# A change to a kernel

A Trainium2 kernel in raw Bass. Each change is traced through the code before it is run; then its result is given, and at the end why.

## The inputs

From the reference program:

~~~python
D_MODEL = 1024
BATCH = 1
SEQ = 1024
DEPTH = 1
CHUNK = 64
HEAD_DIM = 64
NORM_EPS = 1e-6
SB_HEADS = 4
SB_BLOCK = 128
SWA_HEADS = 4
SWA_KV_HEADS = 2
SWA_GROUP = SWA_HEADS // SWA_KV_HEADS
SWA_WINDOW = 128
SWA_WINDOW_CHUNKS = SWA_WINDOW // CHUNK
GLA_HEADS = 4
GLA_DK = 64
GLA_DV = 128
GLA_GATE_RANK = 16
GLA_GATE_TAU = 16.0
SB_W = SB_HEADS * HEAD_DIM
SWA_QW = SWA_HEADS * HEAD_DIM
SWA_KVW = SWA_KV_HEADS * HEAD_DIM
GLA_KW = GLA_HEADS * GLA_DK
GLA_VW = GLA_HEADS * GLA_DV
MIX_W = SB_W + SWA_QW + GLA_VW
IN_SPLITS = (SB_W, SB_W, SB_W, SWA_QW, SWA_KVW, SWA_KVW, GLA_KW, GLA_KW, GLA_VW, GLA_VW, GLA_GATE_RANK)
IN_W = sum(IN_SPLITS)
PEER_HEADS = 8
PEER_KEYS = 128
PEER_EXPERTS = PEER_KEYS * PEER_KEYS
PEER_DQ = 256
PEER_TOPK = 16
PEER_TOKEN_BLOCK = 128
kernel_name = "hybrid_sb_swa_gla_peer_trunk"
F32 = jnp.float32
_drawn_inputs = setup_inputs
def setup_inputs(seed: int = 0) -> dict:
    key = jax.random.key(seed)
    ks = jax.random.split(key, 20)
    n = jax.random.normal
    L, D = DEPTH, D_MODEL
    return {
        "x": n(ks[0], (BATCH, SEQ, D), F32),
        "c": n(ks[1], (BATCH, D), F32),
        "w_ada": n(ks[2], (L, D, 6 * D), F32) * (0.3 * D ** -0.5),
        "b_ada": n(ks[3], (L, 6 * D), F32) * 0.01,
        "g_norm_mix": 1.0 + 0.02 * n(ks[4], (L, D), F32),
        "w_in": n(ks[5], (L, D, IN_W), F32) * D ** -0.5,
        "g_q": 1.0 + 0.02 * n(ks[6], (L, HEAD_DIM), F32),
        "g_k": 1.0 + 0.02 * n(ks[7], (L, HEAD_DIM), F32),
        "sinks": 0.5 * n(ks[8], (L, SWA_HEADS), F32),
        "w_gla_a": n(ks[9], (L, GLA_GATE_RANK, GLA_KW), F32) * GLA_GATE_RANK ** -0.5,
        "b_gla_a": 0.01 * n(ks[10], (L, GLA_KW), F32),
        "g_mix_out": 1.0 + 0.02 * n(ks[11], (L, MIX_W), F32),
        "w_out": n(ks[12], (L, MIX_W, D), F32) * MIX_W ** -0.5,
        "g_norm_ffn": 1.0 + 0.02 * n(ks[13], (L, D), F32),
        "w_peer_q": n(ks[14], (L, D, PEER_HEADS * PEER_DQ), F32) * D ** -0.5,
        "peer_keys": n(ks[15], (L, 2, PEER_KEYS, PEER_DQ // 2), F32) * (PEER_DQ // 2) ** -0.5,
        "peer_u": n(ks[16], (L, PEER_EXPERTS, D), F32) * D ** -0.5,
        "peer_v": n(ks[17], (L, PEER_EXPERTS, D), F32),
    }
def setup_inputs(seed=0):
    import zlib
    import numpy as np
    out = dict(_drawn_inputs(seed))
    spreads = {}
    factors = {'b_ada': 3.414,
     'g_norm_mix': 6.988,
     'g_q': 8.0,
     'g_k': 8.0,
     'sinks': 8.0,
     'w_gla_a': 3.623,
     'b_gla_a': 64.0,
     'g_mix_out': 21.594,
     'g_norm_ffn': 26.198}
    for name, (base, spread) in spreads.items():
        noise = np.random.default_rng([zlib.crc32(name.encode()), seed]).standard_normal(out[name].shape)
        drawn = base * np.exp(spread * noise) if base else spread * noise
        out[name] = __import__('jax').numpy.asarray(drawn.astype(out[name].dtype))
    for name, factor in factors.items():
        out[name] = (out[name] * factor).astype(out[name].dtype)
    return out
~~~

## The kernel

This version passes the check below. Parts that the changes do not touch are left out, as marked.

~~~python
from contextlib import ExitStack
import numpy as np
import concourse.bass as bass
from concourse import mybir
F32 = mybir.dt.float32
F32R = mybir.dt.float32r
U32 = mybir.dt.uint32
ALU = mybir.AluOpType
ACT = mybir.ActivationFunctionType
AX = mybir.AxisListType
LINE = 512
P = 128
T = 1024
NT = T // P
D = 1024
KD = D // P
HALF = 512
EPS = 1e-6
HD = 64
H = 4
DV = 128
CHUNK = 64
NC = T // CHUNK
RANK = 16
TAU = 16.0
# ... lines 26 to 28 left out
NEG = -1.0e30
# ... lines 30 to 33 left out
TM_SBV, TM_SWQ, TM_SWK, TM_SWV, TM_GV, TM_GG = 0, 256, 512, 640, 768, 1280
QKG = 6
SWA_ORDER = (0, 2, 1, 3)
NA = 4
NB_TILES = NT - NA
TA = NA * P
TBD = NB_TILES * P
PICKS = P * NA
class Steps:
    def __init__(self, eng, sem):
        self.eng, self.sem, self.n = eng, sem, 0
    def link(self, ins):
        self.n += 1
        ins.then_inc(self.sem, 1)
        self.eng.wait_ge(self.sem, self.n)
TAKEN = []
def recycle(nc):
    nc.clear_and_free_semaphores(list(TAKEN))
    TAKEN.clear()
    nc.all_engine_barrier()
EXP_AND_LN = 6
def load_exp_and_ln(nc):
    nc.scalar.add_instruction(mybir.InstLoadActFuncSet(
        name=nc.get_next_instruction_name(), engine=mybir.EngineType.Activation, ins=[], outs=[],
        act_func_set_id=EXP_AND_LN))
def allocators(nc, ctx):
    def sb(name, shape, dt=F32):
        return ctx.enter_context(nc.sbuf_tensor(name, shape, dt, align_bytes=LINE if dt is F32R else 32))
    def ps(name, shape, dt=F32):
        return ctx.enter_context(nc.psum_tensor(name, shape, dt))
    def sem(name):
# ... lines 65 to 100 stand in the diff
                                  scale=1.0 / D).then_inc(self.std_ready, 1)
    def split_high(self, act, n):
        act.wait_ge(self.full_ready, n + 1)
        self.nc.scalar.activation(self.columns(self.hi, n), self.full[:, n % 2], ACT.Copy).then_inc(self.hi_ready, 1)
    def prepare(self, dve):
# ... lines 106 to 221 stand in the diff
                norm.prepare(dve)
                dve.wait_ge(c_in, 16)
# ... lines 224 to 255 stand in the diff
        raw = sb("w_in_raw", [P, 2, KD * TMW])
        whi = sb("w_in_hi", [P, 2, KD * TMW], F32R)
        wlo = sb("w_in_lo", [P, KD * TMW], F32R)
        out = ps("w_in_out", [P, 2, 2048])
        HJ = KD // 2
        BUFS = 4
        late = [(m, h) for m in (2, 5, 4, 3) for h in range(2)]
        LAST = len(late) * KD
        ada = [raw[:, b // 2, KD * P + b % 2 * HALF:KD * P + (b % 2 + 1) * HALF] for b in range(BUFS)]
        part = [wide_row[:, b * HALF:(b + 1) * HALF] for b in range(2)]
        decay = wide_row[:, 0:2 * NC].rearrange("p (g n) -> p g n", g=2)
        def spare(at):
            return tm[:, :, at:at + P]
        pre, soft, cum = ([spare(at), spare(at + P)] for at in (TM_GV, TM_GV + 2 * P, TM_GG))
        fresh, lr = spare(TM_GG + 2 * P)[:, 0], spare(TM_GG + 3 * P)[0:RANK]
        wa, ba = tm[0:RANK, 0, TM_SBV:TM_SBV + 2 * P], tm[:, 1, TM_SBV:TM_SBV + 2]
        ADD_AT, LOG_AT, SCAN_AT, EXP_AT, SCALE_AT = 3, 5, 9, 10, 11
        assert SCALE_AT <= NFM + 1 + TM_GV // TMW
        def tiles(a):
            return a.rearrange("p (t c) -> p t c", c=P)
        column = k.late_column
        ada_in = [sem(f"late_w_in{b}") for b in range(BUFS)]
        ada_used, row_ready, row_taken, vec, act_vec = map(sem, (
            "late_w_used", "late_row_ready", "late_row_taken", "late_vec", "gl_act_vec"))
        w_arrived = [sem("w_in_arrived0"), sem("w_in_arrived1")]
        hi_ready, lo_ready, done, evacuated, gate_in, pre_ready, pre_taken, capped, soft_ready, cum_ready, e_ready, \
            q_scaled, k_scaled = map(
                sem, ("w_in_hi_ready", "w_in_lo_ready", "w_in_done", "w_in_evacuated", "gl_gate_in", "gl_pre_ready",
                      "gl_pre_taken", "gl_capped", "gl_soft_ready", "gl_cum_ready", "gl_e_ready", "gl_q_scaled",
# ... lines 285 to 290 left out
        def evacuate(eng, n, who):
# ... lines 292 to 294 left out
            eng.wait_ge(done, n + 1)
# ... lines 296 to 299 left out
            else:
                if j == 0:
                    eng.wait_ge(evacuated, n)
                nc.vector.tensor_copy(tm[:, :, j * TMW:(j + 1) * TMW],
                                      out[:, n % 2].rearrange("p (t c) -> p t c", t=NT)).then_inc(evacuated, 1)
        with nc.Block(no_gpsimd_drain=True) as block:
            @block.sync
            def _(sp):
                def load_late(i):
                    m, h = late[i]
                    for kk in range(KD):
                        n = KD * i + kk
                        if n >= BUFS:
                            sp.wait_ge(ada_used, n - BUFS + 1)
                        src = d["w_ada"][kk * P:(kk + 1) * P, m * D + h * HALF:m * D + (h + 1) * HALF]
                        sp.dma_start(ada[n % BUFS], src).then_inc(ada_in[n % BUFS], 16)
                for n, (kind, j, wide) in enumerate(jobs):
                    if n >= 2:
                        sp.wait_ge(lo_ready, n - 1)
# ... lines 319 to 321 left out
                    if n == 1:
                        for dst, name in ((wa, "w_gla_a"), (ba, "b_gla_col"), (fresh, "chunk_fresh")):
                            src = d[name][:, 0:P] if dst is fresh else d[name]
                            sp.dma_start(dst, src).then_inc(gate_in, 16)
# ... lines 326 to 328 left out
            def _(act):
                def logs(g):
                    act.wait_ge(capped, g + 1)
                    s.link(nc.scalar.activation(soft[g], soft[g], ACT.Exp))
                    nc.scalar.activation(soft[g], soft[g], ACT.Ln, bias=1.0).then_inc(soft_ready, 1)
                def exponentials(g):
                    act.wait_ge(cum_ready, g + 1)
                    nc.scalar.activation(soft[g], cum[g], ACT.Exp, scale=1.0 / TAU).then_inc(e_ready, 1)
                    nc.scalar.activation(pre[g], cum[g], ACT.Exp, scale=-1.0 / TAU).then_inc(e_ready, 1)
                    ends = cum[g].rearrange("p t (n c) -> p t n c", c=CHUNK)[:, :, :, CHUNK - 1]
                    nc.scalar.activation(decay[:, g].rearrange("p (t n) -> p t n", t=NT), ends, ACT.Exp,
                                         scale=1.0 / TAU).then_inc(e_ready, 1)
                s = Steps(act, act_vec)
                load_exp_and_ln(nc)
                for n, (kind, j, wide) in enumerate(jobs):
# ... lines 344 to 346 left out
                    nc.scalar.activation(whi[:, n % 2, 0:KD * wide], raw[:, n % 2, 0:KD * wide],
                                         ACT.Copy).then_inc(hi_ready, 1)
                    if n >= 1:
                        evacuate(act, n - 1, 0)
                    for g in range(2):
                        if n == LOG_AT:
                            logs(g)
                        if n == EXP_AT:
                            if g == 0:
                                act.wait_ge(row_ready, len(late))
# ... lines 357 to 359 left out
            def _(dve):
                s = Steps(dve, vec)
                def accumulate(i):
                    if i >= 2:
                        dve.wait_ge(row_ready, i - 1)
                    for kk in range(KD):
                        n = KD * i + kk
                        dve.wait_ge(ada_in[n % BUFS], 16 * (n // BUFS + 1))
                        c = k.c_act[:, kk:kk + 1]
                        if kk == 0:
                            last = nc.vector.tensor_scalar(part[i % 2], ada[n % BUFS], c, None, ALU.mult)
                        else:
                            dve.wait_ge(ada_used, n)
                            last = nc.vector.scalar_tensor_tensor(part[i % 2], ada[n % BUFS], c, part[i % 2],
                                                                  ALU.mult, ALU.add)
                        last.then_inc(ada_used, 1)
                def take(i):
                    m, h = late[i]
                    which, js, at = m // 3, slice(h * HJ, (h + 1) * HJ), slice(h * HALF, (h + 1) * HALF)
                    row = out[:, (i + 1) % 2, 3 * HALF:4 * HALF]
                    dve.wait_ge(row_ready, i + 1)
                    if m in (2, 5):
                        gate = (k.gate1, k.gate2)[which][:, at]
                        nc.vector.tensor_tensor(gate, gate, row, ALU.subtract).then_inc(row_taken, 1)
                    elif m == 3:
                        nc.vector.tensor_tensor(k.shift[:, which, js], k.b_col[:, m, js], row[:, 0:HJ],
                                                ALU.subtract).then_inc(row_taken, 1)
                    else:
                        s.link(nc.vector.tensor_tensor(column[:], k.b_col[:, m, js], row[:, 0:HJ], ALU.subtract))
                        nc.vector.scalar_tensor_tensor(k.scale[:, which, js], column[:], 1.0, k.g_col[:, which, js],
                                                       ALU.add, ALU.mult).then_inc(row_taken, 1)
                def add_bias(g):
                    if g == 0:
                        dve.wait_ge(gate_in, 48)
                    for h in range(2):
                        dve.wait_ge(pre_ready, 2 * g + h + 1)
                        last = nc.vector.tensor_scalar(pre[g][:, h * NA:(h + 1) * NA],
                                                       tiles(out[:, h, 2 * HALF:3 * HALF]),
                                                       ba[:, g:g + 1], None, ALU.add)
# ... lines 399 to 401 left out
                def accumulate_logs(g):
                    dve.wait_ge(soft_ready, g + 1)
                    s.link(nc.vector.scalar_tensor_tensor(pre[g], soft[g], -1.0, pre[g], ALU.mult, ALU.min))
                    for t in range(NT):
                        last = nc.vector.tensor_tensor_scan(cum[g][:, t], fresh, pre[g][:, t], 0.0, ALU.mult, ALU.add)
# ... lines 407 to 412 left out
                for n, (kind, j, wide) in enumerate(jobs):
                    dve.wait_ge(hi_ready, n + 1)
                    if n >= 1:
                        dve.wait_ge(done, n)
                    nc.vector.tensor_tensor(wlo[:, 0:KD * wide], raw[:, n % 2, 0:KD * wide],
                                            whi[:, n % 2, 0:KD * wide].bitcast(F32), ALU.subtract).then_inc(lo_ready, 1)
                    if n >= 1:
                        evacuate(dve, n - 1, 1)
                    if 2 <= n < len(late) + 2:
                        take(n - 2)
                    if n < len(late):
                        accumulate(n)
# ... lines 425 to 436 left out
            def _(pe):
                def late_rows(i):
                    m, h = late[i]
                    row = out[:, (i + 1) % 2, 3 * HALF:4 * HALF]
                    pe.wait_ge(ada_used, KD * (i + 1))
                    if i >= 2:
                        pe.wait_ge(row_taken, i - 1)
                    if m in (2, 5):
                        mm = nc.tensor.matmul(row, k.neg_ones[:], part[i % 2], start=True, stop=True)
                    else:
                        for j in range(HJ):
                            mm = nc.tensor.matmul(row[:, j:j + 1], part[i % 2][:, j * P:(j + 1) * P], k.neg_ones[:, 0:1],
                                                  start=True, stop=True)
                    mm.then_inc(row_ready, 1)
                def gate_rows(g):
                    if g == 0:
                        pe.wait_ge(gate_in, 48)
                        pe.wait_ge(evacuated, 1)
                    for h in range(2):
                        if g:
                            pe.wait_ge(pre_taken, h + 1)
                        nc.tensor.matmul(out[:, h, 2 * HALF:3 * HALF], wa[:, g * P:(g + 1) * P], lr[:, h * NA:(h + 1) * NA],
                                         start=True, stop=True).then_inc(pre_ready, 1)
                for n, (kind, j, wide) in enumerate(jobs):
                    if n in (ADD_AT, ADD_AT + 1):
                        gate_rows(n - ADD_AT)
                    pe.wait_ge(hi_ready, n + 1)
                    if kind == "tm":
                        pe.wait_ge(row_taken, min(n - 2, len(late)))
# ... lines 466 to 470 left out
                    if kind == "tm":
                        for t in range(NT):
                            at = slice(t * P, (t + 1) * P)
                            low_weights_last = [(hi, wh), (lo, wh)] * KD + [(hi, wl)] * KD
                            for i, (a, b) in enumerate(low_weights_last):
                                if t == 0 and i == 2 * KD:
                                    pe.wait_ge(lo_ready, n + 1)
                                kk = i // 2 if i < 2 * KD else i - 2 * KD
                                mm = nc.tensor.matmul(out[:, n % 2, t * TMW:(t + 1) * TMW], a[:, kk, at], b[:, kk],
                                                      start=i == 0, stop=i == 3 * KD - 1)
                    else:
                        for s in range(2):
                            at = slice(s * HALF, (s + 1) * HALF)
                            for i, (a, b) in enumerate([(wh, hi), (wh, lo)] * KD + [(wl, hi)] * KD):
                                if s == 0 and i == 2 * KD:
                                    pe.wait_ge(lo_ready, n + 1)
                                kk = i // 2 if i < 2 * KD else i - 2 * KD
# ... lines 488 to 492 left out
def stick_breaking(nc, k, d, fm, tm, o, w_out):
# ... lines 494 to 496 left out
    SCALE_AT = SQRT_AT + 3
    assert SCALE_AT + 2 * NT <= len(units)
    DEPTH = 3
# ... lines 500 to 502 left out
    with ExitStack() as ctx:
        sb, ps, sem = allocators(nc, ctx)
# ... lines 505 to 508 left out
        square = sb("sb_square", [P, 2, D - H * HD])
# ... lines 510 to 512 left out
        rstd = sb("sb_rstd", [P, NT, 3 * H])
# ... lines 514 to 516 left out
        q_scaled, z_ready, capped, e_ready, l_ready, p_ready, run_ready, logw_ready, w_ready, pv_done, o_out, vec, \
            squared, summed, rooted, rstd_ready, head_summed, head_rooted, scaled, eps_ready = \
            map(sem, ("q_scaled", "z_ready", "capped", "e_ready", "l_ready", "p_ready", "run_ready", "logw_ready",
                      "w_ready", "pv_done", "o_out", "sb_vec", "sb_squared", "sb_summed", "sb_rooted", "sb_rstd_ready",
                      "sb_head_summed", "sb_head_rooted", "sb_scaled", "sb_eps_ready"))
        with nc.Block(no_gpsimd_drain=True) as block:
# ... lines 523 to 570 left out
            def _(dve):
                s = Steps(dve, vec)
                nc.vector.memset(eps[:], EPS).then_inc(eps_ready, 1)
# ... lines 574 to 589 left out
                def head_out(h):
                    src = out[:, h % 2].rearrange("p (t c) -> p t c", t=NT)
                    at = slice(h * HD, (h + 1) * HD)
                    dve.wait_ge(pv_done, NT * (h + 1))
                    nc.vector.tensor_copy(o[:, :, at], src).then_inc(o_out, 1)
                    dve.wait_ge(o_out, h + 1)
                    s.link(nc.vector.tensor_tensor(head_square[:], o[:, :, at], o[:, :, at], ALU.mult))
                    nc.vector.tensor_reduce(ssq[:, :, h], head_square[:], AX.X, ALU.add).then_inc(head_summed, 1)
# ... lines 598 to 600 left out
                def sum_rest(m):
                    dve.wait_ge(squared, m + 1)
                    part = square[:, m % 2]
# ... lines 604 to 629 left out
                part = o[:, :, 0:H * HD].rearrange("p t (g c) -> p t g c", g=H)
# ... lines 631 to 634 left out
            def _(pool):
# ... lines 636 to 641 left out
                def scale(m, part):
# ... lines 643 to 651 left out
                def extra(u):
                    if u < NT:
                        squares(u)
                    m, part = divmod(u - SCALE_AT, 2)
# ... lines 656 to 680 left out
            def _(act):
                def log1p(u):
                    j = units[u][1]
                    act.wait_ge(capped, u + 1)
                    part = soft[:, u % DEPTH, j * P:T]
# ... lines 686 to 692 left out
                for u, (h, j) in enumerate(units):
# ... lines 694 to 699 left out
                    if u == SQRT_AT:
                        act.wait_ge(eps_ready, 1)
                        act.wait_ge(summed, NT)
                        nc.scalar.activation(std[:, :, H:2 * H], ssq[:, :, H:2 * H], ACT.Sqrt, bias=eps[:, 0:1],
                                             scale=1.0 / HD)
                        nc.scalar.activation(std[:, :, 2 * H:], ssq[:, :, 2 * H:], ACT.Sqrt, bias=eps[:, 0:1],
                                             scale=1.0 / DV).then_inc(rooted, 1)
                        load_exp_and_ln(nc)
                act.wait_ge(head_summed, 2 * H - 1)
                nc.scalar.activation(std[:, :, 0:H], ssq[:, :, 0:H], ACT.Sqrt, bias=eps[:, 0:1],
                                     scale=1.0 / HD).then_inc(head_rooted, 1)
def sliding_window(nc, k, d, tm, o):
    W2 = 2 * P
    with ExitStack() as ctx:
        sb, ps, sem = allocators(nc, ctx)
        bias = sb("sw_bias", [P, H, W2])
# ... lines 716 to 726 left out
        turned = ps("sw_turned", [P, 2 * H, P])
# ... lines 728 to 738 left out
        with nc.Block(no_gpsimd_drain=True) as block:
# ... lines 740 to 745 left out
            def _(pool):
                pool.wait_ge(gain_in, 16)
                pool.wait_ge(sig_ready, 1)
                for t in range(NT):
                    part = tm[:, t, TM_GG:TM_GG + H * DV]
# ... lines 751 to 754 left out
            def _(act):
                nc.scalar.activation(sig[:], tm[:, :, TM_GG:TM_GG + H * DV], ACT.Sigmoid).then_inc(sig_ready, 1)
                for j in range(3):
                    act.wait_ge(qk_turned, j + 1)
                    src = (raw if j != 1 else turned)[:].rearrange("p a b -> p (a b)")
                    nc.scalar.activation(qk[:, j], src, ACT.Copy).then_inc(qk_ready, 1)
                for m in range(NT):
                    act.wait_ge(logit_ready, m + 1)
                    part = logit[:, m % 2, :, cols(m)]
# ... lines 764 to 771 left out
            def _(dve):
                s = Steps(dve, vec)
                dve.wait_ge(sw_in, 32)
                def finish(m):
# ... lines 776 to 782 left out
                    dst = o[:, m, 256:512].rearrange("p (h c) -> p h c", h=H)
                    src = out[:, b, 0:H * HD].rearrange("p (h c) -> p h c", h=H)
# ... lines 785 to 806 left out
            def _(pe):
                for j in range(3):
                    dst = (raw if j != 1 else turned)[:].rearrange("p a b -> p (a b)")
# ... lines 810 to 825 left out
                def turn(m):
                    pe.wait_ge(e_ready, m + 1)
                    if m >= 1:
                        pe.wait_ge(pt_ready, m)
                    for _, half in window(m):
                        for c in range(H):
                            mm = nc.tensor.transpose(turned[:, half * H + c], logit[:, m % 2, c, half * P:(half + 1) * P],
                                                     k.ident[:])
                    mm.then_inc(turned_ready, 1)
# ... lines 835 to 851 left out
def gated_linear(nc, k, d, fm, tm, decays, o):
    with ExitStack() as ctx:
        sb, ps, sem = allocators(nc, ctx)
# ... lines 855 to 863 left out
        square = sb("gl_square", [P, 2, QKG, HD])
        ssq = sb("gl_ssq", [P, NT, QKG])
        rstd = sb("gl_rstd", [P, NT, QKG])
# ... lines 867 to 878 left out
        with nc.Block() as block:
# ... lines 880 to 897 left out
            def _(pe):
# ... lines 899 to 921 left out
                def outputs(m):
# ... lines 923 to 926 left out
                    for h in range(H):
# ... lines 928 to 930 left out
                        for n in (2 * m, 2 * m + 1):
                            if n == 0:
                                continue
                            part = slice(n % 2 * CHUNK, (n % 2 + 1) * CHUNK)
# ... lines 935 to 999 left out
def split_in_place(nc, ctx, name, shape, side="left"):
    start = -(-nc.sbuf_base // LINE) * LINE
    raw = ctx.enter_context(nc.sbuf_tensor(name, shape, F32, side=side, align_bytes=LINE))
# ... lines 1003 to 1007 left out
    def load(self, sp, half, dst):
        sp.dma_start(dst[:], self.d["w_out"][:, half * HALF:(half + 1) * HALF]
                     .rearrange("(k p) n -> p k n", p=P)).then_inc(self.arrived[half], 16)
def project_out_and_norm(nc, k, d, o, w_out, x1, his, los, load_ahead):
    with ExitStack() as ctx:
        sb, ps, sem = allocators(nc, ctx)
        SLOTS = 3
        PIECES = 4
        KQ = KD // PIECES
        hi = sb("po_hi", [P, 2, KD, P], F32R)
        lo = sb("po_lo", [P, 2, KD, P], F32R)
# ... lines 1019 to 1022 left out
        ssq, std, rstd = (sb("po_" + n, [P, NT]) for n in ("ssq", "std", "rstd"))
        eps = sb("po_eps", [P, 1])
        turned = ps("po_turned", [P, 2, KD, P])
        y = ps("po_y", [P, 2, HALF])
        turned2 = ps("po_turned2", [P, KD, P])
        x_in = [sem(f"po_x_in{b}") for b in range(SLOTS)]
# ... lines 1029 to 1037 left out
        def columns(parts, t):
            return parts[t // NA][:, :, t % NA * P:(t % NA + 1) * P]
# ... lines 1040 to 1043 left out
        with nc.Block(no_gpsimd_drain=True) as block:
# ... lines 1045 to 1057 left out
                def split_low(t):
                    pool.wait_ge(hi2_ready, t + 1)
                    nc.gpsimd.tensor_tensor(columns(los, t), blocks(t), columns(his, t).bitcast(F32),
                                            ALU.subtract).then_inc(lo2_ready, 1)
# ... lines 1062 to 1074 left out
                def split_high(t):
                    act.wait_ge(turned_ready, t + 1)
                    if t >= 2:
                        act.wait_ge(y_ready, ends[t - 2] + 1)
                    nc.scalar.activation(hi[:, t % 2], turned[:, t % 2], ACT.Copy).then_inc(hi_ready, 1)
                def deviation(t):
                    act.wait_ge(x1_ready, ends[t] + 1)
                    nc.scalar.activation(slot(t), o[:, t], ACT.Square, accum_out=ssq[:, t:t + 1]).then_inc(ssq_ready, 1)
                    act.wait_ge(ssq_ready, t + 1)
                    nc.scalar.activation(std[:, t:t + 1], ssq[:, t:t + 1], ACT.Sqrt, bias=eps[:, 0:1],
                                         scale=1.0 / D).then_inc(std_ready, 1)
# ... lines 1086 to 1113 left out
                def split_low(t):
                    dve.wait_ge(hi_ready, t + 1)
                    if t >= 2:
                        dve.wait_ge(y_ready, ends[t - 2] + 1)
                    nc.vector.tensor_tensor(lo[:, t % 2], turned[:, t % 2], hi[:, t % 2].bitcast(F32),
                                            ALU.subtract).then_inc(lo_ready, 1)
# ... lines 1120 to 1127 left out
                def normalise(t):
                    dve.wait_ge(std_ready, t + 1)
                    nc.vector.reciprocal(rstd[:, t:t + 1], std[:, t:t + 1]).then_inc(rstd_ready, 1)
                    dve.wait_ge(rstd_ready, t + 1)
                    nc.vector.tensor_scalar(slot(t), o[:, t], rstd[:, t:t + 1], None, ALU.mult).then_inc(normed, 1)
                def modulate(t):
                    dve.wait_ge(turned2_ready, t + 1)
                    for j in range(KD):
                        last = nc.vector.tensor_scalar(blocks(t)[:, j], turned2[:, j], k.scale[:, 1, j:j + 1],
                                                       k.shift[:, 1, j:j + 1], ALU.mult, ALU.add)
                    last.then_inc(full_ready, 1)
# ... lines 1139 to 1160 left out
                def turn(t):
                    if t >= 2:
                        pe.wait_ge(lo_ready, t - 1)
                    for j in range(KD):
                        mm = nc.tensor.transpose(turned[:, t % 2, j], o[:, t, j * P:(j + 1) * P], k.ident[:])
                    mm.then_inc(turned_ready, 1)
# ... lines 1167 to 1195 left out
PER_HEAD = 6
PER_STEP = 18
# ... lines 1198 to 1203 left out
        sb, ps, sem = allocators(nc, ctx)
        self.nc, self.src, self.hi, self.lo, self.acts, self.base = nc, d["peer_u"], hi, lo, acts, base
        self.u, self.uhi, self.ulo = inputs.u, inputs.uhi, inputs.ulo
        self.out = sb(tag + "act", [P, 2, TA])
        self.ps = ps(tag + "dots", [P, 2, TA])
# ... lines 1209 to 1212 left out
    def load(self, sp, n, c):
        at = n + self.base
        src = self.src[at] if isinstance(n, int) else self.src[bass.ds(at, 1)].rearrange("a p k i -> (a p) k i")
        sp.dma_start(self.u[:, c], src).then_inc(self.u_in[c], 16)
# ... lines 1217 to 1225 left out
        dst = self.acts[at] if isinstance(n, int) else self.acts[bass.ds(at, 1)].rearrange("a i t -> (a i) t")
# ... lines 1227 to 1230 left out
    def split_high(self, act, n, c, turn, first):
        act.wait_ge(self.u_in[c], 16 * turn + 16)
        if not first:
            act.wait_ge(self.dots_ready, n - 1)
        self.nc.scalar.activation(self.uhi[:, c], self.u[:, c], ACT.Copy).then_inc(self.uhi_ready, 1)
    def split_low(self, eng, n, c, first):
        eng.wait_ge(self.uhi_ready, n + 1)
        if not first:
            eng.wait_ge(self.dots_ready, n - 1)
        eng.tensor_tensor(self.ulo[:, c], self.u[:, c], self.uhi[:, c].bitcast(F32),
                          ALU.subtract).then_inc(self.ulo_ready, 1)
# ... lines 1242 to 1245 left out
        for kk in range(KD):
# ... lines 1247 to 1250 left out
        for kk in range(KD):
# ... lines 1252 to 1259 left out
class ExpertInputs:
    def __init__(self, nc, ctx, d):
        sem = allocators(nc, ctx)[2]
        def sb(name, shape, dt=F32):
            return ctx.enter_context(nc.sbuf_tensor(name, shape, dt, side="right", align_bytes=LINE if dt is F32R else 32))
# ... lines 1265 to 1273 left out
        src = self.d["peer_u"][n] if isinstance(n, int) else \
# ... lines 1275 to 1277 left out
        src = self.d["peer_v"][n] if isinstance(n, int) else \
# ... lines 1279 to 1285 left out
        for kk in (slice(0, KD // 2), slice(KD // 2, KD)):
# ... lines 1287 to 1294 left out
        sb, ps, sem = allocators(nc, ctx)
        self.d = d
        self.raw, self.keys, self.iota = sb("ro_raw", [P, 2, KD, P]), sb("ro_keys", [P, 2, KEYS]), sb("ro_iota", [P, TOPK])
        self.w_in, self.const_in = nc.alloc_semaphore("ro_w_in"), nc.alloc_semaphore("ro_const_in")
    def load(self, sp):
        sp.dma_start(self.raw[:], self.d["w_peer_q"][0]).then_inc(self.w_in, 16)
        sp.dma_start(self.keys[:], self.d["peer_keys_T"]).then_inc(self.const_in, 16)
        sp.dma_start(self.iota[:], self.d["iota_rep"][:, 0:TOPK]).then_inc(self.const_in, 16)
# ... lines 1303 to 1310 left out
        sb, ps, sem = allocators(nc, ctx)
# ... lines 1312 to 1314 left out
        raw, keys, iota, w_in, const_in = inputs.raw, inputs.keys, inputs.iota, inputs.w_in, inputs.const_in
# ... lines 1316 to 1341 left out
        turned_ready, copied, picked = sem("ro_turned_ready"), sem("ro_copied"), sem("ro_picked")
        token_ready, expert_ready = sem("ro_token_ready"), sem("ro_expert_ready")
        LINKS = 26
        with nc.Block(no_gpsimd_drain=True) as block:
# ... lines 1346 to 1503 left out
                    def link(ins):
                        done[0] += 1
                        ins.then_inc(vec, 1)
                        dve.wait_ge(vec, base + done[0])
                        dve.nop(nofuse=True)
# ... lines 1509 to 1577 left out
        sb, ps, sem = allocators(nc, ctx)
# ... lines 1579 to 1597 left out
        with nc.Block(no_gpsimd_drain=True) as block:
# ... lines 1599 to 1694 left out
def experts(nc, k, d, hi, lo, total, scratch, acts, sparse, x1, result, stream):
# ... lines 1696 to 1698 left out
    HELD = NY // 4
# ... lines 1700 to 1703 left out
        sb, ps, sem = allocators(nc, ctx)
# ... lines 1705 to 1730 left out
        which = sparse.row[:].rearrange("p q t -> p (q t)")
# ... lines 1732 to 1739 left out
        with nc.Block(no_gpsimd_drain=True) as block:
# ... lines 1741 to 1845 left out
                def multiply(s, b, j, first):
                    i, h = j // 2, j % 2
                    act.wait_ge(row_in[i], 16 * s + 16)
                    act.wait_ge(pick_weighted, s + 1)
                    if not first or j >= 2:
                        act.wait_ge(row_added, 2 * PER * s + j - 1)
                    nc.scalar.activation(prod[:, h], ring[:, i, h * HALF:(h + 1) * HALF], ACT.Copy,
                                         scale=present[:, b, i:i + 1]).then_inc(prod_ready, 1)
# ... lines 1854 to 1984 left out
class Sparse:
    def __init__(self, nc, ctx):
        def sb(name, shape, dt=F32):
            return ctx.enter_context(nc.sbuf_tensor(name, shape, dt, side="right"))
        self.token = sb("sp_token", [P, NA])
        self.row = sb("sp_row", [P, P, NA], U32)
        self.place = sb("sp_place", [P, P, NA], U32)
        self.gate = sb("sp_gate", [P, P, NA])
def trunk(nc, d, out):
# ... lines 1994 to 1996 left out
    acts = nc.dram_tensor("act_scratch", [KEYS, P, TA], F32)
    with ExitStack() as ctx:
        sb, ps, sem = allocators(nc, ctx)
        k = Kept()
        k.ident = sb("ident", [P, P])
        k.shift, k.scale = sb("shift", [P, 2, KD]), sb("scale", [P, 2, KD])
        k.gate2 = sb("gate2", [P, D])
        with ExitStack() as mix:
            def sbm(name, shape, dt=F32):
                return mix.enter_context(nc.sbuf_tensor(name, shape, dt, side="right"))
# ... lines 2007 to 2054 left out
    w_in = x["w_in"][0]
# ... lines 2056 to 2067 left out
    bias = np.where(((chunk_gap == 0) | (chunk_gap == 1))[:, None, :], -slopes[None, :, None] * dist[:, None, :], NEG)
# ... lines 2069 to 2106 left out
~~~

## The check

Each version is built for the chip and then run in the instruction-level simulator with its race detector on. The run must end, and the outputs must be finite and agree with the reference within bounds. A version can fail by a data race, a semaphore race, a deadlock, NaN or inf, wrong values, a read of memory that it has not written, or a refusal by the build. The simulator fills memory that was never written with NaN and refuses most reads of bytes that still belong to an earlier tile.

## Change 1, to the kernel above

~~~diff
--- before.py
+++ after.py
@@ -65,36 +65,34 @@
         TAKEN.append(nc.alloc_semaphore(name))
         return TAKEN[-1]
     return sb, ps, sem
+ON_SCALAR = KD // 2
 class Norm:
     def __init__(self, nc, ctx, k, src, which, hi, lo, tag):
         sb, ps, sem = allocators(nc, ctx)
         self.nc, self.k, self.src, self.which, self.hi, self.lo = nc, k, src, which, hi, lo
-        self.x = sb(tag + "x", [P, 4, D])
+        self.x = sb(tag + "x", [P, NT, D])
         self.square = sb(tag + "square", [P, D])
         self.ssq = sb(tag + "ssq", [P, NT])
         self.std = sb(tag + "std", [P, NT])
         self.rstd = sb(tag + "rstd", [P, NT])
         self.eps = sb(tag + "eps", [P, 1])
-        self.xn = sb(tag + "xn", [P, 2, D])
         self.full = sb(tag + "full", [P, 2, KD, P])
         self.turned = ps(tag + "turned", [P, 2, KD, P])
-        self.x_in = [sem(tag + f"x_in{b}") for b in range(4)]
+        self.x_in = [sem(tag + f"x_in{n}") for n in range(NT)]
         (self.ssq_ready, self.std_ready, self.rstd_ready, self.normed, self.turned_ready, self.full_ready,
-         self.hi_ready, self.lo_ready, self.eps_ready) = map(
+         self.hi_ready, self.lo_ready, self.eps_ready, self.part_ready) = map(
             sem, [tag + n for n in ("ssq_ready", "std_ready", "rstd_ready", "normed", "turned_ready", "full_ready",
-                                    "hi_ready", "lo_ready", "eps_ready")])
+                                    "hi_ready", "lo_ready", "eps_ready", "part_ready")])
     def columns(self, parts, n):
         per = NT // len(parts)
         return parts[n // per][:, :, n % per * P:(n % per + 1) * P]
     def load(self, sp, n):
-        if n >= 4:
-            sp.wait_ge(self.normed, n - 3)
-        sp.dma_start(self.x[:, n % 4], self.src[n * P:(n + 1) * P, :]).then_inc(self.x_in[n % 4], 16)
+        sp.dma_start(self.x[:, n], self.src[n * P:(n + 1) * P, :]).then_inc(self.x_in[n], 16)
     def deviation(self, act, n):
-        act.wait_ge(self.x_in[n % 4], 16 * (n // 4 + 1))
+        act.wait_ge(self.x_in[n], 16)
         if n == 0:
             act.wait_ge(self.eps_ready, 1)
-        self.nc.scalar.activation(self.square[:], self.x[:, n % 4], ACT.Square,
+        self.nc.scalar.activation(self.square[:], self.x[:, n], ACT.Square,
                                   accum_out=self.ssq[:, n:n + 1]).then_inc(self.ssq_ready, 1)
         act.wait_ge(self.ssq_ready, n + 1)
         self.nc.scalar.activation(self.std[:, n:n + 1], self.ssq[:, n:n + 1], ACT.Sqrt, bias=self.eps[:, 0:1],
@@ -106,116 +104,128 @@
         self.nc.vector.memset(self.eps[:], EPS).then_inc(self.eps_ready, 1)
     def normalise(self, dve, n):
         dve.wait_ge(self.std_ready, n + 1)
-        dve.wait_ge(self.x_in[n % 4], 16 * (n // 4 + 1))
+        dve.wait_ge(self.x_in[n], 16)
         self.nc.vector.reciprocal(self.rstd[:, n:n + 1], self.std[:, n:n + 1]).then_inc(self.rstd_ready, 1)
         dve.wait_ge(self.rstd_ready, n + 1)
-        if n >= 2:
-            dve.wait_ge(self.turned_ready, n - 1)
-        self.nc.vector.tensor_scalar(self.xn[:, n % 2], self.x[:, n % 4], self.rstd[:, n:n + 1], None,
+        self.nc.vector.tensor_scalar(self.x[:, n], self.x[:, n], self.rstd[:, n:n + 1], None,
                                      ALU.mult).then_inc(self.normed, 1)
     def modulate(self, dve, n):
         dve.wait_ge(self.turned_ready, n + 1)
         if n >= 2:
             dve.wait_ge(self.lo_ready, n - 1)
-        for j in range(KD):
+        for j in range(0 if n % 2 else ON_SCALAR, KD):
             last = self.nc.vector.tensor_scalar(self.full[:, n % 2, j], self.turned[:, n % 2, j],
                                                 self.k.scale[:, self.which, j:j + 1],
                                                 self.k.shift[:, self.which, j:j + 1], ALU.mult, ALU.add)
         last.then_inc(self.full_ready, 1)
-    def split_low(self, pool, n):
-        pool.wait_ge(self.hi_ready, n + 1)
-        self.nc.gpsimd.tensor_tensor(self.columns(self.lo, n), self.full[:, n % 2],
-                                     self.columns(self.hi, n).bitcast(F32), ALU.subtract).then_inc(self.lo_ready, 1)
+    def modulate_rest(self, act, n):
+        act.wait_ge(self.turned_ready, n + 1)
+        if n >= 2:
+            act.wait_ge(self.lo_ready, n - 1)
+        for j in range(ON_SCALAR):
+            last = self.nc.scalar.activation(self.full[:, n % 2, j], self.turned[:, n % 2, j], ACT.Identity,
+                                             bias=self.k.shift[:, self.which, j:j + 1],
+                                             scale=self.k.scale[:, self.which, j:j + 1])
+        last.then_inc(self.part_ready, 1)
+        act.wait_ge(self.part_ready, n // 2 + 1)
+    def split_low(self, eng, n):
+        eng.wait_ge(self.hi_ready, n + 1)
+        return eng.tensor_tensor(self.columns(self.lo, n), self.full[:, n % 2],
+                                     self.columns(self.hi, n).bitcast(F32), ALU.subtract)
     def turn(self, pe, n):
         pe.wait_ge(self.normed, n + 1)
         if n >= 2:
             pe.wait_ge(self.full_ready, n - 1)
+            pe.wait_ge(self.part_ready, n // 2)
         for j in range(KD):
-            mm = self.nc.tensor.transpose(self.turned[:, n % 2, j], self.xn[:, n % 2, j * P:(j + 1) * P],
+            mm = self.nc.tensor.transpose(self.turned[:, n % 2, j], self.x[:, n, j * P:(j + 1) * P],
                                           self.k.ident[:])
         mm.then_inc(self.turned_ready, 1)
-    def on_scalar(self, act):
-        self.deviation(act, 0)
-        self.deviation(act, 1)
-        for n in range(NT):
-            if n + 2 < NT:
-                self.deviation(act, n + 2)
-            self.split_high(act, n)
-    def on_vector(self, dve):
-        self.normalise(dve, 0)
-        self.normalise(dve, 1)
-        for n in range(NT):
-            self.modulate(dve, n)
-            if n + 2 < NT:
-                self.normalise(dve, n + 2)
-    def on_gpsimd(self, pool):
-        for n in range(NT):
-            self.split_low(pool, n)
 def adaln_and_norm(nc, k, d, constants, hi, lo):
     with ExitStack() as ctx:
         sb, ps, sem = allocators(nc, ctx)
         norm = Norm(nc, ctx, k, d["x"], 0, (hi,), (lo,), "n1_")
         HJ = KD // 2
-        BUF = 4
+        AHEAD = 3
         c_raw = sb("c_raw", [P, KD])
         c_sig = sb("c_sig", [P, KD])
         c_act = k.c_act
         c_rep = sb("c_rep", [P, KD, P])
         b_col, g_col = k.b_col, k.g_col
-        w = sb("w_ada_half", [P, BUF, KD, HALF])
+        w = sb("w_ada_half", [P, 4, KD, HALF])
+        part = sb("ada_part", [P, 2, HALF])
         masked = sb("ada_masked", [P, HJ, P])
         column = sb("ada_column", [P, HJ])
-        row = ps("mod_row", [P, BUF, HALF])
-        w_in = [sem(f"ada_w_in{b}") for b in range(BUF)]
-        const_in, c_in, small_in, c_sig_ready, c_ready, row_ready, row_taken, vec = map(sem, (
-            "const_in", "ada_c_in", "ada_small_in", "c_sig_ready", "c_ready", "mod_row_ready", "mod_row_taken",
-            "ada_vec"))
-        halves = [(m, h) for m in (1, 0) for h in range(2)]
-        with nc.Block() as block:
+        row = ps("mod_row", [P, 2, HALF])
+        sums = ps("mod_sums", [P, 2, HALF])
+        w_in = [[sem(f"ada_w_in{i}_{q}") for q in range(2)] for i in range(4)]
+        const_in, c_in, small_in, gate_in, c_sig_ready, c_ready, row_ready, row_taken, part_ready, sums_ready, vec, \
+            shift_ready, scale_ready = map(sem, (
+                "const_in", "ada_c_in", "ada_small_in", "ada_gate_in", "c_sig_ready", "c_ready", "mod_row_ready",
+                "mod_row_taken", "ada_part_ready", "mod_sums_ready", "ada_vec", "ada_shift_ready", "ada_scale_ready"))
+        with nc.Block(no_gpsimd_drain=True) as block:
             @block.sync
             def _(sp):
-                def load_half(i):
-                    m, h = halves[i]
-                    src = d["w_ada"][:, m * D + h * HALF:m * D + (h + 1) * HALF].rearrange("(k p) n -> p k n", p=P)
-                    sp.dma_start(w[:, i % BUF], src).then_inc(w_in[i % BUF], 16)
+                def load_half(i, m, h):
+                    for q in range(2):
+                        ks = slice(q * HJ, (q + 1) * HJ)
+                        src = d["w_ada"][:, m * D + h * HALF:m * D + (h + 1) * HALF].rearrange("(k p) n -> p k n", p=P)
+                        sp.dma_start(w[:, i, ks], src[:, ks]).then_inc(w_in[i][q], 16)
                 sp.dma_start(c_raw[:], d["c_col"]).then_inc(c_in, 16)
-                load_half(0)
+                load_half(0, 0, 0)
                 for dst, name in constants:
                     sp.dma_start(dst[:], d[name]).then_inc(const_in, 16)
                 for dst, name in ((b_col, "b_ada_col"), (g_col, "g_norm_col")):
                     sp.dma_start(dst[:], d[name]).then_inc(small_in, 16)
+                load_half(2, 1, 0)
+                load_half(1, 0, 1)
+                load_half(3, 1, 1)
+                for n in range(NT):
+                    norm.load(sp, n)
                 for which, dst in enumerate((k.gate1, k.gate2)):
-                    sp.dma_start(dst[:], d["b_gate_rep"][:, which]).then_inc(small_in, 16)
-                load_half(1)
-                load_half(2)
-                norm.load(sp, 0)
-                load_half(3)
-                for n in range(1, NT):
-                    norm.load(sp, n)
+                    sp.dma_start(dst[:], d["b_gate_rep"][:, which]).then_inc(gate_in, 16)
             @block.scalar
             def _(act):
                 act.wait_ge(c_in, 16)
                 nc.scalar.activation(c_sig[:], c_raw[:], ACT.Sigmoid).then_inc(c_sig_ready, 1)
-                norm.on_scalar(act)
+                for n in range(AHEAD):
+                    norm.deviation(act, n)
+                act.wait_ge(shift_ready, 2)
+                act.wait_ge(scale_ready, 2)
+                for n in range(NT):
+                    if n % 2 == 0:
+                        norm.modulate_rest(act, n)
+                    norm.split_high(act, n)
+                    if n + AHEAD < NT:
+                        norm.deviation(act, n + AHEAD)
             @block.gpsimd
             def _(pool):
-                norm.on_gpsimd(pool)
+                for n in range(NT - 1):
+                    norm.split_low(pool, n).then_inc(norm.lo_ready, 1)
+                pool.wait_ge(norm.lo_ready, NT - 1)
             @block.tensor
             def _(pe):
-                def multiply(i):
-                    pe.wait_ge(w_in[i], 16)
+                def scale_row(h):
                     for kk in range(KD):
-                        mm = nc.tensor.matmul(row[:, i], c_rep[:, kk], w[:, i, kk],
+                        if kk % HJ == 0:
+                            pe.wait_ge(w_in[2 + h][kk // HJ], 16)
+                        mm = nc.tensor.matmul(row[:, h], c_rep[:, kk], w[:, 2 + h, kk],
                                               start=kk == 0, stop=kk == KD - 1)
                     mm.then_inc(row_ready, 1)
+                def shift_sums(h):
+                    pe.wait_ge(part_ready, h + 1)
+                    for j in range(HJ):
+                        mm = nc.tensor.matmul(sums[:, h, j:j + 1], part[:, h, j * P:(j + 1) * P], k.neg_ones[:, 0:1],
+                                              start=True, stop=True)
+                    mm.then_inc(sums_ready, 1)
                 pe.wait_ge(c_ready, 1)
-                for i in range(4):
-                    multiply(i)
+                scale_row(0)
                 pe.wait_ge(const_in, 16 * len(constants))
-                norm.turn(pe, 0)
+                shift_sums(0)
+                scale_row(1)
+                shift_sums(1)
                 for n in range(NT):
-                    if n + 1 < NT:
-                        norm.turn(pe, n + 1)
+                    norm.turn(pe, n)
             @block.vector
             def _(dve):
                 s = Steps(dve, vec)
@@ -224,32 +234,51 @@
                 dve.wait_ge(c_sig_ready, 1)
                 s.link(nc.vector.tensor_tensor(c_act[:], c_raw[:], c_sig[:], ALU.mult))
                 nc.vector.tensor_copy(c_rep[:], c_act[:].unsqueeze(2).to_broadcast([P, KD, P])).then_inc(c_ready, 1)
-                dve.wait_ge(small_in, 64)
-                dve.wait_ge(const_in, 16 * len(constants))
-                def take(i):
-                    m, h = halves[i]
+                def accumulate(h):
+                    for kk in range(KD):
+                        if kk % HJ == 0:
+                            dve.wait_ge(w_in[h][kk // HJ], 16)
+                        c = c_act[:, kk:kk + 1]
+                        if kk == 0:
+                            s.link(nc.vector.tensor_scalar(part[:, h], w[:, h, kk], c, None, ALU.mult))
+                            continue
+                        last = nc.vector.scalar_tensor_tensor(part[:, h], w[:, h, kk], c, part[:, h], ALU.mult, ALU.add)
+                        if kk < KD - 1:
+                            s.link(last)
+                    last.then_inc(part_ready, 1)
+                def take_shift(h):
                     js = slice(h * HJ, (h + 1) * HJ)
-                    dve.wait_ge(row_ready, i + 1)
-                    nc.vector.tensor_tensor(masked[:], row[:, i].rearrange("p (j c) -> p j c", j=HJ),
+                    dve.wait_ge(sums_ready, h + 1)
+                    nc.vector.tensor_tensor(k.shift[:, 0, js], b_col[:, 0, js], sums[:, h, 0:HJ], ALU.subtract).then_inc(shift_ready, 1)
+                def take_scale(h):
+                    js = slice(h * HJ, (h + 1) * HJ)
+                    dve.wait_ge(row_ready, h + 1)
+                    nc.vector.tensor_tensor(masked[:], row[:, h].rearrange("p (j c) -> p j c", j=HJ),
                                             k.ident[:].unsqueeze(1).to_broadcast([P, HJ, P]),
                                             ALU.mult).then_inc(row_taken, 1)
-                    dve.wait_ge(row_taken, i + 1)
+                    dve.wait_ge(row_taken, h + 1)
                     s.link(nc.vector.tensor_reduce(column[:], masked[:], AX.X, ALU.add))
-                    if m == 0:
-                        s.link(nc.vector.tensor_tensor(k.shift[:, 0, js], column[:], b_col[:, m, js], ALU.add))
-                    else:
-                        s.link(nc.vector.tensor_tensor(column[:], column[:], b_col[:, m, js], ALU.add))
-                        s.link(nc.vector.scalar_tensor_tensor(k.scale[:, 0, js], column[:], 1.0,
-                                                              g_col[:, 0, js], ALU.add, ALU.mult))
-                for i in range(3):
-                    take(i)
-                norm.normalise(dve, 0)
-                norm.normalise(dve, 1)
-                take(3)
+                    s.link(nc.vector.tensor_tensor(column[:], column[:], b_col[:, 1, js], ALU.add))
+                    nc.vector.scalar_tensor_tensor(k.scale[:, 0, js], column[:], 1.0, g_col[:, 0, js],
+                                                   ALU.add, ALU.mult).then_inc(scale_ready, 1)
+                accumulate(0)
+                dve.wait_ge(small_in, 32)
+                dve.wait_ge(const_in, 16 * len(constants))
+                accumulate(1)
+                take_scale(0)
+                take_shift(0)
+                for n in range(AHEAD):
+                    norm.normalise(dve, n)
+                take_shift(1)
+                take_scale(1)
+                dve.wait_ge(shift_ready, 2)
+                dve.wait_ge(scale_ready, 2)
                 for n in range(NT):
                     norm.modulate(dve, n)
-                    if n + 2 < NT:
-                        norm.normalise(dve, n + 2)
+                    if n + AHEAD < NT:
+                        norm.normalise(dve, n + AHEAD)
+                norm.split_low(dve, NT - 1)
+                dve.wait_ge(gate_in, 32)
 def project_in(nc, k, d, hi, lo, fm, tm, wide_row):
     with ExitStack() as ctx:
         sb, ps, sem = allocators(nc, ctx)
~~~

### Trace

1. Hunks in diff order.
   - Norm state: `x` grows from 4 to `NT` slots, `xn` goes, `x_in` becomes 8 semaphores, and `part_ready` is added. `load` loses its wait.
   - `normalise` works in place. `modulate` covers j=4..7 on even n. `modulate_rest` is new on ScalarE. `split_low` returns its instruction. `turn` reads `x` and waits on `part_ready`. The `on_*` drivers go.
   - adaln buffers: `part` and `sums` are new, `row` shrinks to 2 banks, `w_in` becomes 4x2, and `gate_in`, `shift_ready`, `scale_ready`, `part_ready` and `sums_ready` are added. The Block gains `no_gpsimd_drain=True`.
   - Queues: loads are reordered. The shift comes from a VectorE sum plus `neg_ones` matmuls, the scale from matmul rows. VectorE performs the last `split_low`.

2. PSUM space. `turned` is 2*8*128*4 = 8 KiB, 4 banks. `row` is 2*512*4 = 4 KiB, 2 banks. `sums` is another 2. The total is 8, the same as the earlier 4+4.

3. SBUF. `x` adds 16 KiB, `xn` frees 8 and `part` adds 4, a net 12 KiB per partition. Local buffers are about x 32, square 4, full 8, w 64, part 4, c_rep 4 and masked 2: 118 KiB. If `hi` and `lo` hold all 1024 tokens of F32R they take 64, giving 182. Gates add 8. That is about 190 against the roughly 208 KiB that the Trainium skill calls usable. The remaining allocations are in left-out lines 2007 to 2054, so the sum cannot be completed; the printed sizes leave room.

4. Weight slots. `load_half(0, 0, 0)` puts m=0,h=0 in slot 0, `(1, 0, 1)` m=0,h=1 in slot 1, `(2, 1, 0)` and `(3, 1, 1)` the two m=1 halves in 2 and 3. VectorE's `accumulate(h)` reads slots 0 and 1, the shift; PE's `scale_row(h)` reads `w[:, 2 + h]`, the scale. Each reader waits for 16 on `w_in[..][0]` at kk=0 and on `[1]` at kk=4. Each semaphore has one DMA, so no other increment can meet the wait.

5. Shift arithmetic. Does the sign survive? `part[:, h]` gathers w*c over kk. The matmul contracts 128 partitions with `neg_ones[:, 0:1]`, giving the negative sum for each of 128 columns as partitions. `b_col - sums` is then b plus the product. Columns j=0..3 of half h map to `js`, as before. Is `start=True` on each column harmful? Nothing accumulates, and clearing bits leaves data untouched by the Trainium skill's PSUM page.

6. Accumulation order. kk=0 is linked, kk=1..6 are linked, and kk=7 increments `part_ready`. PE waits `h + 1`. `accumulate(1)` writes the other half of `part`, so it cannot disturb the read for h=0. `c_act` was linked earlier.

7. `neg_ones` on its first use. PE waits `const_in` for all constants before `shift_sums(0)`. Whether `neg_ones` is among `constants` lies in left-out lines. The passing project_in uses it on PE and shows no load in its printed lines; nothing printed contradicts an earlier load.

8. Small constants. `small_in` now has two DMAs, `b_col` and `g_col`, hence 32, waited before both takes. The gates go to `gate_in`, 2*16=32, waited at VectorE's end, so they land before the Block ends.

9. `column` in `take_scale`. The final scalar_tensor_tensor is no longer linked. Its read of `column` and the second call's reduce write are on VectorE, a FIFO queue, with normalisations, the masked product and its `row_taken` wait between. The only later reader of `k.scale` waits `scale_ready >= 2`. `masked` is rewritten only after the first reduce was linked. Closed.

10. Bank sharing in the takes. `take_shift(0)` reads sums bank 0 after `sums_ready` 1, while PE may write row bank 1 or sums bank 1. `take_scale(0)` reads row bank 0. No bank is shared.

11. In-place normalise. n=0: `std_ready` 1 follows ScalarE's wait on `ssq_ready` 1, so the Square has finished reading `x[:, 0]`. VectorE overwrites it and increments `normed`; PE's `turn(0)` waits 1. Slots are never reused, so the removed wait in `load` protects nothing now. n=7 behaves alike.

12. Split of modulation. For n=0, ScalarE reads `turned[:, 0, 0:4]`, exactly 2 KiB, one bank; VectorE reads j=4..7, the next bank. Both write disjoint parts of `full[:, 0]`. Identity with pointer scale and bias computes scale*in+bias, with a PSUM input legal for ScalarE. Both columns are complete, since ScalarE waits 2 on each ready semaphore.

13. Reuse of `turned`. `turn(2)` waits `full_ready` 1 and `part_ready` 1. `turn(3)` waits 2 and 1; slot 1 has only VectorE readers. `turn(6)` waits 5 and 3, with rest 0, 2 and 4 done. `turn(7)` waits 6 and 3. Correct for every slot.

14. Reuse of `full`. `modulate(2)` and `modulate_rest(2)` wait `lo_ready` 1, which follows GpSimd's subtraction of n=0 and, through `hi_ready`, the high split's read. At n=7 VectorE waits 6. `split_high(0)` comes behind the `part_ready` 1 wait at the end of `modulate_rest(0)` and waits `full_ready` 1 itself, so both writers are covered; GpSimd inherits both through `hi_ready`.

15. Tail. GpSimd does n=0..6 and waits `lo_ready` 7, which replaces the drain. VectorE's `split_low(7)` waits `hi_ready` 8, which follows its own `full_ready` 8. Its columns of `lo` are disjoint from GpSimd's. It has no increment, but `lo_ready` 8 has no waiter here; the Block's end on VectorE must cover it. Only the GpSimd drain is named as omitted.

16. Deadlock check. ScalarE makes deviations 0..2 without needing any scale or shift. VectorE normalises 0..2 with `std_ready` 3, then takes the rest, which PE supplies after `part_ready` 2, already issued. In the loop, `normalise(3)` needs deviation 3, behind `split_high(0)`, which needs `full_ready` 1, already given by `modulate(0)`. At n=4, `normalise(7)` needs deviation 7 after `split_high(4)`, fed by `modulate(4)`. No cycle.

17. Forecast. No ordering fault was found. The riskiest access is the shared modulation of `turned`, closed by `pe.wait_ge(self.part_ready, n // 2)` and the bank split at j=4. Residual doubt is SBUF space and the hidden load of `neg_ones`. A pass is expected.

Verdict before the run: it passes the check (chance of passing: 80 in 100).

### Result

The version passed the check.

## Why change 1 passed

A near version failed with a data race:

~~~text
PsumBankConflict: PSUM bank conflict (core 0): PE WRITE(mod_sums) and the earlier DVE READ(mod_sums) both use PSUM bank 6, partitions 0-31, and nothing orders them: the earlier instruction is DVE instruction #24 and engine PE is only synchronized with DVE instructions through #19.
Prior Instruction I-359 : DVE TensorTensor wait:S[mod_sums_ready]>=1 out=[dt.float32@shift_set:[[16, 128], [1, 4]]] in=[dt.float32@b_col_set:[[48, 128], [1, 4]], dt.float32@mod_sums_set:[[8, 128], [1, 4]]] op=AluOpType.subtract  update:S[ada_shift_ready]++1
[cut]
~~~

From that version to this one (the hunks that bear on the fault; 3 others are left out):

~~~diff
--- before.py
+++ after.py
@@ -66,5 +66,5 @@
         return TAKEN[-1]
     return sb, ps, sem
-ON_SCALAR = 2
+ON_SCALAR = KD // 2
 class Norm:
     def __init__(self, nc, ctx, k, src, which, hi, lo, tag):
@@ -114,5 +114,5 @@
         if n >= 2:
             dve.wait_ge(self.lo_ready, n - 1)
-        for j in range(ON_SCALAR, KD):
+        for j in range(0 if n % 2 else ON_SCALAR, KD):
             last = self.nc.vector.tensor_scalar(self.full[:, n % 2, j], self.turned[:, n % 2, j],
                                                 self.k.scale[:, self.which, j:j + 1],
@@ -158,5 +158,5 @@
         column = sb("ada_column", [P, HJ])
         row = ps("mod_row", [P, 2, HALF])
-        sums = ps("mod_sums", [P, 2, HJ])
+        sums = ps("mod_sums", [P, 2, HALF])
         w_in = [[sem(f"ada_w_in{i}_{q}") for q in range(2)] for i in range(4)]
         const_in, c_in, small_in, gate_in, c_sig_ready, c_ready, row_ready, row_taken, part_ready, sums_ready, vec, \
@@ -249,5 +250,5 @@
                     js = slice(h * HJ, (h + 1) * HJ)
                     dve.wait_ge(sums_ready, h + 1)
-                    nc.vector.tensor_tensor(k.shift[:, 0, js], b_col[:, 0, js], sums[:, h], ALU.subtract).then_inc(shift_ready, 1)
+                    nc.vector.tensor_tensor(k.shift[:, 0, js], b_col[:, 0, js], sums[:, h, 0:HJ], ALU.subtract).then_inc(shift_ready, 1)
                 def take_scale(h):
                     js = slice(h * HJ, (h + 1) * HJ)
~~~

The easiest break was the shift sum. `shift_sums(1)` waits only on `part_ready`, which `accumulate(1)` gives before `take_shift(0)` runs, so PE may write the second half while VectorE reads the first.

`sums = ps("mod_sums", [P, 2, HALF])` keeps this right: each half is 512 fp32, a full 2 KiB bank, and `sums[:, h, 0:HJ]` reads the same four columns as before. `turned` takes 4 banks, `row` 2 and `sums` 2, filling all 8.

The near version had `[P, 2, HJ]`, with both halves in one bank. Its message names a PE write and DVE #24's read of `mod_sums` in bank 6, with PE synchronized only through DVE #19. The read waits `mod_sums_ready` >= 1, so it is `take_shift(0)`; the write is likely in `shift_sums(1)`.

The rule is in the Trainium skill's PSUM page and the message: two engines on one bank and quadrant must be ordered, even at different addresses.

`ON_SCALAR = KD // 2` matters likewise. ScalarE reads j=0..3 of an even n, exactly one bank, and VectorE j=4..7, the next. With 2, VectorE's j=2,3 would share ScalarE's bank, with no wait between the two. That second conflict is likely; the near version had `ON_SCALAR = 2`, but the part of its message shown names only `mod_sums`.

On a chip. No chip run of this version is shown, and a pass in the simulator leaves that open.

The trace in hindsight. The forecast was right. Step 10 decided it: the two halves of `sums` are in different banks, so reading one while PE writes the other is no conflict. Step 12 closed the matching risk in `turned`.

Step 9 is false in "The only later reader of `k.scale`": both `modulate` on VectorE and `modulate_rest` on ScalarE read this part, though each queue waits `scale_ready` at 2.

Step 3's total and step 7's load of `neg_ones` rested on left-out lines, and step 15 guessed that the Block's end covers the last `split_low`. The pass settles all three for the check.

To carry over. When a change lets one engine fill part of a PSUM tensor while another reads a different part, check that the two parts lie in separate 2 KiB banks, or find the wait that orders them; disjoint columns are not enough.
